# A change to a kernel

A Trainium2 kernel in Tile for eight cores. Each change is traced through the code before it is run; then its result is given, and at the end why.

## The inputs

From the reference program:

~~~python
D_MODEL = 1024
BATCH = 1
SEQ = 512
DEPTH = 2
N_A_LAYERS = DEPTH // 2
N_B_LAYERS = DEPTH - N_A_LAYERS
N_HEADS = 8
A_HEAD_DIM = 64
A_QK_WIDTH = N_HEADS * 2 * A_HEAD_DIM
A_V_WIDTH = N_HEADS * 2 * A_HEAD_DIM
B_GROUPS = ((128, 1), (512, 4), (2048, 16))
B_NUM_GROUPS = len(B_GROUPS)
B_HEAD_DIM = 64
B_QK_WIDTH = B_NUM_GROUPS * N_HEADS * B_HEAD_DIM
B_OUT_WIDTH = N_HEADS * B_HEAD_DIM
Q_BLOCK = 128
REL_BUCKETS = 32
REL_MAX_EXACT = 16
REL_MAX_DIST = 2048
MOE_GROUPS = 4
MOE_EXPERTS_PER_GROUP = 8
MOE_EXPERTS = MOE_GROUPS * MOE_EXPERTS_PER_GROUP
MOE_TOP_K = 2
MOE_HIDDEN = 512
MOE_BLOCK = 128
EPS = 1e-6
kernel_name = 'hybrid_yoco_diffattn_dilated_hmoe'
~~~

The reference program's inputs, by name, type and shape, before any split over the cores:

~~~text
x: bfloat16 [1, 512, 1024]
c: bfloat16 [1, 1024]
rel_bias: bfloat16 [32, 8]
ada_w: bfloat16 [2, 1024, 6144]
ada_b: bfloat16 [2, 6144]
norm_attn: bfloat16 [2, 1024]
norm_ffn: bfloat16 [2, 1024]
a_w_qkv: bfloat16 [1, 1024, 3072]
a_q_norm: bfloat16 [1, 64]
a_k_norm: bfloat16 [1, 64]
a_lambda: bfloat16 [1, 4, 64]
a_subln: bfloat16 [1, 128]
a_w_o: bfloat16 [1, 1024, 1024]
kv_norm: bfloat16 [1024]
kv_ada_w: bfloat16 [1024, 2048]
kv_ada_b: bfloat16 [2048]
kv_w: bfloat16 [1024, 3072]
kv_k_norm: bfloat16 [3, 64]
b_w_q: bfloat16 [1, 1024, 1536]
b_q_norm: bfloat16 [1, 3, 64]
b_w_o: bfloat16 [1, 512, 1024]
moe_w_group: bfloat16 [2, 1024, 4]
moe_b_group: bfloat16 [2, 4]
moe_w_expert: bfloat16 [2, 1024, 32]
moe_b_expert: bfloat16 [2, 32]
moe_w_gate: bfloat16 [2, 32, 1024, 512]
moe_w_up: bfloat16 [2, 32, 1024, 512]
moe_w_down: bfloat16 [2, 32, 512, 1024]
~~~

## The kernel

This version passes the check below. Parts that the changes do not touch are left out, as marked.

~~~python
import math
import numpy as np
import ml_dtypes
import concourse.bass as bass
import concourse.tile as tile
from concourse import mybir
BF = mybir.dt.bfloat16
F16 = mybir.dt.float16
F32 = mybir.dt.float32
AF = mybir.ActivationFunctionType
OP = mybir.AluOpType
AX = mybir.AxisListType.X
GROUPS = [list(range(8))]
EPS = 1e-6
NEG = -1.0e30
C = 128
def input_shard_spec():
    e = (None, ("core_a", "core_b", "hbm"), None, None)
    return {
        "rel_bias": (None, ("core_a", "core_b", "hbm")),
        "moe_w_gate": e,
        "moe_w_up": e,
        "moe_w_down": e,
    }
def _bucket(n):
    n = np.maximum(n, 0)
    nf = np.maximum(n, 1).astype(np.float32)
    large = 16 + (np.log(nf / np.float32(16)) / np.float32(math.log(2048 / 16)) * np.float32(16)).astype(np.int32)
    large = np.minimum(large, 31)
    return np.where(n < 16, n, large)
def _onehot():
    oh = np.zeros((33, 640 + 9 * 256), np.float32)
    def put(col, d, ok):
        oh[_bucket(np.array(d)) if ok else 32, col] = 1.0
# ... lines 35 to 46 left out
def kernel(tc, ins, outs, dbg=None):
    nc = tc.nc
    V, A, G, T, SP = nc.vector, nc.scalar, nc.gpsimd, nc.tensor, nc.sync
    pid = SP.partition_id()
    def sl(i, n=1):
        return bass.ds(pid * n, n) if i is None else i
# ... lines 53 to 59 left out
    NOH = 640 + 9 * 256
    bias_d = nc.dram_tensor("bias_scratch", [1, NOH], BF)
    from contextlib import ExitStack
    with ExitStack() as st:
        P1 = st.enter_context(tc.sbuf_pool(name="const", bufs=1))
        PP = st.enter_context(tc.psum_pool(name="ps", bufs=1))
        def ps(shape, dt=F32, name="psa"):
            return PP.tile(shape, dt, name=name, tag="a", bufs=4)
        def psw(shape, dt=F32, name="psw"):
            return PP.tile(shape, dt, name=name, tag="w", bufs=2)
        def sb(shape, dt, name, tag=None, bufs=None):
            kw = {}
            if tag is not None:
                kw["tag"] = tag
            if bufs is not None:
                kw["bufs"] = bufs
            return P1.tile(shape, dt, name=name, **kw)
        A.preload_act_table_set("natural_log_exp_and_others")
        def behind(i, *before):
            for b in before:
                tc.add_manual_dep(i.ins, b.ins.name, mybir.DependencyInfo(mybir.DependencyClass.NoSync, mybir.DependencyReason.DATA), reason="issue order")
        def gate(dma, after):
            if after is not None:
                tc.add_manual_dep(dma.ins, after.ins.name,
                                  mybir.DependencyInfo(mybir.DependencyClass.Sync, mybir.DependencyReason.DATA), reason="load window")
        craw = sb([128, 8], BF, "craw")
        A.dma_start(out=craw[:], in_=ins["c"][0].rearrange("(k p) -> p k", p=128))
        rb = sb([33, 1], BF, "rb")
        G.memset(rb[:], NEG)
        A.dma_start(out=rb[0:32, :], in_=ins["rel_bias"][:, :])
# ... lines 90 to 94 left out
        A.dma_start(out=cstb[:].rearrange("p a b -> p (a b)"), in_=cst_d[:, :])
        ohs = sb([33, NOH], BF, "ohs", tag="D")
        SP.dma_start(out=ohs[:], in_=oh_d[:, :])
        xtok = sb([128, 4, 1024], BF, "xtok", tag="A")
# ... lines 99 to 107 left out
        G.dma_start(out=vec[8:24, :], in_=ins["norm_attn"][:, :].rearrange("l (k p) -> (l k) p", p=128))
        lamt = sb([1, 4, 64], BF, "lamt")
        G.dma_start(out=lamt[:], in_=ins["a_lambda"][:, :, :])
# ... lines 111 to 113 left out
        ew = [[None] * 12, [None] * 12]
        def load_experts(L, lo, hi, after=None):
            for i in range(lo, hi):
                e, w = divmod(i, 3)
                src = ins[("moe_w_gate", "moe_w_up", "moe_w_down")[w]][L, e].rearrange("(k p) m -> p k m", p=128)
                t = sb([128, 4, 1024] if w == 2 else [128, 8, 512], BF, f"we{L}{i}", tag="w", bufs=9)
                gate(SP.dma_start(out=t[:], in_=src), after)
                ew[L][i] = t
        identb = cstb[:, 0, :]
        Jb = cstb[:, 1, :]
        Ub = cstb[:, 2, :]
        identf = sb([128, 128], F32, "identf")
# ... lines 126 to 128 left out
        iotah = sb([128, 128], F16, "iotah")
# ... lines 130 to 141 left out
        def rsqrt(out, in_, n, tmp):
            A.activation(tmp, in_, AF.Ln, scale=1.0 / n, bias=epst[0:in_.shape[0], :])
            A.activation(out, tmp, AF.Exp, scale=-0.5)
# ... lines 145 to 152 left out
        V.tensor_tensor(chl[:, :, 1], cact[:], chl[:, :, 0], op=OP.subtract)
        def modmat(pst, idx, wt, boff):
            for k in range(8):
                T.matmul(pst[:, idx, :], wt(k), chl[:, k, :], start=k == 0, stop=False)
            T.matmul(pst[:, idx, :], adb[0:1, boff:boff + 128], e10[:], start=False, stop=True)
        brow = sb([1, NOH], BF, "brow", tag="brow")
        strip0 = sb([128, 512], BF, "strip0")
# ... lines 160 to 192 left out
        adaR = [sb([128, 8, 512], BF, f"adaR{i}", tag="w", bufs=9) for i in range(3)]
        for dst, a0, n, src in ((0, 0, 512, ins["ada_w"][0].rearrange("(k p) m -> p k m", p=128)[:, :, bass.ds(pid * 512 + 2048, 512)]),
# ... lines 195 to 199 left out
            if dst > 0:
                tc.add_manual_dep(ld.ins, st0.ins.name, mybir.DependencyInfo(mybir.DependencyClass.NoSync, mybir.DependencyReason.DATA), reason="bias first")
# ... lines 202 to 204 left out
        wS = sb([128, 8, 576], F16, "wS")
        wBf = wS[:].bitcast(BF)
# ... lines 207 to 209 left out
        for g in range(9):
            src = bqv[:, g] if g < 3 else bkv[:, g - 3]
            gate(SP.dma_start(out=wB[:, :, g, :], in_=src[:, :, bass.ds(pid, 1), :].rearrange("p k h d -> p k (h d)")), mod0_i)
        xown = sb([64, 1024], BF, "xown", tag="hs")
# ... lines 214 to 219 left out
        for L in range(2):
# ... lines 221 to 225 left out
            gate(SP.dma_start(out=b[:, 4:36], in_=ins["moe_b_expert"][L:L + 1, :]), mod0_i)
            wr.append(w)
            rbias.append(b)
        load_experts(0, 0, 3, mod0_i)
        xT = sb([128, 8, 512], BF, "xT", tag="B")
        for jj in range(2):
            pt = [psw([128, 4, 2, 2, 128], BF, "xTp") for _ in range(1)]
            pt = pt[0]
            for k in range(8):
                for j in range(2):
                    T.transpose(pt[:, k // 2, k % 2, j, :], xtok[:, jj * 2 + j, k * 128:(k + 1) * 128], identb)
            src = pt[:].rearrange("p a b j t -> p (a b) (j t)")
            V.tensor_copy(xT[:, 0:4, jj * 256:(jj + 1) * 256], src[:, 0:4, :])
            A.copy(xT[:, 4:8, jj * 256:(jj + 1) * 256], src[:, 4:8, :])
        colv = sb([128, 64], F32, "colv")
        vps = ps([128, 64], BF, "vps")
        T.transpose(vps[:], vec[:], identb[0:64, 0:64])
        V.tensor_copy(colv[:, 8:24], vps[:, 8:24])
        V.tensor_copy(colv[:, 48:50], vps[:, 48:50])
        s0 = sb([128, 8], F32, "s0")
        s0_i = V.scalar_tensor_tensor(s0[:], M0[:, 8:16], 1.0, colv[:, 8:16], op0=OP.add, op1=OP.mult)
        wf = wqkv[:].rearrange("p k j d -> p k (j d)")
        shB = sb([128, 8, 128], F16, "shB", tag="pT", bufs=2)
        V.tensor_copy(shB[:], M0[:, 0:8].unsqueeze(2).to_broadcast([128, 8, 128]))
        bBp = psw([128, 384], F32, "bBp")
        for k in range(8):
            T.matmul(bBp[:], shB[:, k, :], wf[:, k, :], start=k == 0, stop=k == 7)
        bB = sb([128, 384], F32, "bB", tag="xr", bufs=2)
        A.copy(bB[:], bBp[:])
        whi = sb([128, 8, 384], F16, "whi", tag="C")
        wlo = sb([128, 8, 256], F16, "wlo", tag="F")
        qp = [ps([128, 384], F32, f"qp{j}") for j in range(4)]
        for k in range(8):
            A.activation(whi[:, k, :], wf[:, k, :], AF.Copy, scale=s0[:, k:k + 1])
            V.scalar_tensor_tensor(wlo[:, k, :], wf[:, k, 0:256], s0[:, k:k + 1], whi[:, k, 0:256], op0=OP.mult, op1=OP.subtract)
            for j in range(4):
                xk = xT[:, k, j * 128:(j + 1) * 128]
                T.matmul(qp[j][:], xk, whi[:, k, :], start=k == 0, stop=False, skip_group_check=True)
                T.matmul(qp[j][:, 0:256], xk, wlo[:, k, :], start=False, stop=k == 7, skip_group_check=True)
        vec2 = sb([64, 128], BF, "vec2")
        G.memset(vec2[:], 0.0)
        bq = ins["b_q_norm"]
        bk = ins["kv_k_norm"]
        for dst, src in ((vec2[50:51, :], ins["a_subln"][:, :]),
                         (vec2[24:40, :], ins["norm_ffn"][:, :].rearrange("l (k p) -> (l k) p", p=128)),
                         (vec2[40:48, :], ins["kv_norm"][:].rearrange("(k p) -> k p", p=128)),
                         (vec2[51:52, :].rearrange("o (g d) -> o g d", g=2), bq[:, 0:2, :]),
                         (vec2[52:53, :].rearrange("o (g d) -> o g d", g=2), bk[0:2, :].unsqueeze(0)),
                         (vec2[53:54, 64:128], bq[:, 2, :]),
                         (vec2[54:55, 64:128], bk[2:3, :])):
            gate(G.dma_start(out=dst, in_=src), s0_i)
        ssq = sb([128, 4], F32, "ssq")
        junk = sb([128, 1024], F32, "junk", tag="ST")
        for j in range(4):
            A.activation(junk[:], xtok[:, j, :], AF.Square, accum_out=ssq[:, j:j + 1])
        rst = sb([128, 4], F32, "rst")
        tmp4 = sb([128, 4], F32, "tmp4")
        rsqrt(rst[:], ssq[:], 1024, tmp4[:])
        gq0 = sb([128, 1], F32, "gq0")
        V.tensor_tensor(gq0[:], colv[:, 48:49], colv[:, 49:50], op=OP.mult)
        V.tensor_scalar(gq0[:], gq0[:], 0.125, None, op0=OP.mult)
        qk = sb([128, 4, 256], F32, "qk", tag="S")
        v32 = sb([128, 4, 128], F32, "v32", tag="sqx")
        v16 = sb([128, 2, 4, 128], F16, "v16", tag="v1")
        qkn = sb([128, 4, 256], F32, "qkn", tag="F")
        sq = sb([128, 4, 256], F32, "sq", tag="ST")
        sqs = sb([128, 4, 4], F32, "sqs")
        lnt = sb([128, 4, 4], F32, "lnt")
        rq = sb([128, 4, 4], F32, "rq")
        tqk = psw([128, 2, 512], F32, "tqk")
        qTh = sb([128, 512], F16, "qTh", tag="qTh")
        qTl = sb([128, 512], F16, "qTl", tag="qTl")
        kTh = sb([128, 512], F16, "kTh", tag="kTh")
        kTl = sb([128, 512], F16, "kTl", tag="kTl")
        for j in range(4):
            V.scalar_tensor_tensor(qk[:, j, :], qp[j][:, 0:256], rst[:, j:j + 1], bB[:, 0:256], op0=OP.mult, op1=OP.add)
            A.activation(sq[:, j, :], qk[:, j, :], AF.Square)
            V.tensor_reduce(sqs[:, j, :], sq[:, j, :].rearrange("p (a d) -> p a d", a=4), AX, OP.add)
            rsqrt(rq[:, j, :], sqs[:, j, :], 64, lnt[:, j, :])
            V.tensor_tensor(qkn[:, j, :].rearrange("p (a d) -> p a d", a=4), qk[:, j, :].rearrange("p (a d) -> p a d", a=4),
                            rq[:, j, :].unsqueeze(2).to_broadcast([128, 4, 64]), op=OP.mult)
            for i in range(2):
                last_t = T.transpose(tqk[:, i, j * 128:(j + 1) * 128], qkn[:, j, i * 128:(i + 1) * 128], identf[:])
            js = slice(j * 128, (j + 1) * 128)
            A.activation(qTh[:, js], tqk[:, 0, js], AF.Copy, scale=gq0[:])
            A.copy(kTh[:, js], tqk[:, 1, js])
            V.scalar_tensor_tensor(qTl[:, js], tqk[:, 0, js], gq0[:], qTh[:, js], op0=OP.mult, op1=OP.subtract)
            V.tensor_tensor(kTl[:, js], tqk[:, 1, js], kTh[:, js], op=OP.subtract)
        for j in range(4):
            V.scalar_tensor_tensor(v32[:, j, :], qp[j][:, 256:384], rst[:, j:j + 1], bB[:, 256:384], op0=OP.mult, op1=OP.add)
        A.copy(v16[:, 0, :, :], v32[:])
        G.tensor_tensor(v16[:, 1, :, :], v32[:], v16[:, 0, :, :], op=OP.subtract)
        modR = sb([128, 12], F32, "modR")
        MR = sb([128, 8, 12], F32, "MR")
        mpR = psw([128, 12, 2], F32, "mpR")
        with tc.issue_after(last_t.ins):
            for m in range(12):
                modmat(mpR, m, lambda k: adaR[m // 4][:, k, (m % 4) * 128:(m % 4 + 1) * 128], 256 + m * 128)
        V.tensor_reduce(modR[:], mpR[:], AX, OP.add)
        with tc.collective(replica_groups=GROUPS, shared_outs=[MR[:]], sems=1) as cc:
            inc = cc.remote_dma_broadcast_einops(MR[:], modR[:], remote_sem=cc.sems[0], repeat="R p v -> S p R v")
            cc.wait_inc(cc.sems[0], inc, acquire=[MR[:]])
        vps2 = ps([128, 64], BF, "vps2")
        T.transpose(vps2[:], vec2[:], identb[0:64, 0:64])
        V.tensor_copy(colv[:, 24:48], vps2[:, 24:48])
        V.tensor_copy(colv[:, 50:55], vps2[:, 50:55])
        gB = sb([128, 2], F32, "gB")
        V.tensor_tensor(gB[:], colv[:, 51:54:2], colv[:, 52:55:2], op=OP.mult)
        V.tensor_scalar(gB[:], gB[:], 0.125, None, op0=OP.mult)
        gsub = sb([128, 1], F32, "gsub")
        V.tensor_scalar(gsub[:], colv[:, 50:51], 0.8, None, op0=OP.mult)
        junk3 = sb([128, 128], F32, "junk3")
        nmx = sb([128, 8], F32, "nmx")
        lsum = sb([128, 8], F32, "lsum")
        of = sb([128, 4, 128], F32, "of", tag="rt")
        on = sb([128, 4, 128], F32, "on", tag="sqx")
        oss = sb([128, 4], F32, "oss")
        rr = sb([128, 8], F32, "rr")
        ro = sb([128, 4], F32, "ro")
        lno = sb([128, 4], F32, "lno")
        oTp = None
        for i in (3, 2, 1, 0):
            n = (i + 1) * 128
            p16 = sb([128, 2, 512], F16, "p16", tag="p16", bufs=2)
            lg = psw([128, 2, 512], F32, "lg")
            for c in range(2):
                T.matmul(lg[:, c, 0:n], Jb, strip0[:, (3 - i) * 128:512], start=True, stop=False, skip_group_check=True)
            for t, (a, b) in enumerate(((qTh, kTh), (qTh, kTl), (qTl, kTh))):
                for c in range(2):
                    T.matmul(lg[:, c, 0:n], a[c * 64:(c + 1) * 64, i * 128:(i + 1) * 128], b[c * 64:(c + 1) * 64, 0:n],
                             start=False, stop=t == 2, skip_group_check=True)
            V.reduce_max(nmx[:, 2 * i:2 * i + 2], lg[:, :, 0:n], axis=AX, negate=True)
            for c in range(2):
                u = i * 2 + c
                A.activation(p16[:, c, 0:n], lg[:, c, 0:n], AF.Exp, bias=nmx[:, u:u + 1], accum_out=lsum[:, u:u + 1])
            V.reciprocal(rr[:, 2 * i:2 * i + 2], lsum[:, 2 * i:2 * i + 2])
            V.tensor_scalar(rr[:, 2 * i + 1:2 * i + 2], rr[:, 2 * i + 1:2 * i + 2], nlam[:], None, op0=OP.mult)
            pT = sb([128, 2, 4, 128], F16, "pT", tag="pT", bufs=2)
            tp = ps([128, 2, 4, 128], F16, "tp")
            for c in range(2):
                for kt in range(i + 1):
                    T.transpose(tp[:, c, kt, :], p16[:, c, kt * 128:(kt + 1) * 128], identh[:])
            V.tensor_copy(pT[:, 0, 0:i + 1, :], tp[:, 0, 0:i + 1, :])
            A.copy(pT[:, 1, 0:i + 1, :], tp[:, 1, 0:i + 1, :])
            op = ps([128, 2, 128], F32, "op")
            for c in range(2):
                for kt in range(i + 1):
                    for hl_ in range(2):
                        T.matmul(op[:, c, :], pT[:, c, kt, :], v16[:, hl_, kt, :], start=kt == 0 and hl_ == 0, stop=kt == i and hl_ == 1)
            V.tensor_scalar(of[:, i, :], op[:, 0, :], rr[:, 2 * i:2 * i + 1], None, op0=OP.mult)
            V.scalar_tensor_tensor(of[:, i, :], op[:, 1, :], rr[:, 2 * i + 1:2 * i + 2], of[:, i, :], op0=OP.mult, op1=OP.add)
            A.activation(junk3[:], of[:, i, :], AF.Square, accum_out=oss[:, i:i + 1])
            rsqrt(ro[:, i:i + 1], oss[:, i:i + 1], 128, lno[:, i:i + 1])
            V.tensor_scalar(on[:, i, :], of[:, i, :], ro[:, i:i + 1], None, op0=OP.mult)
        oTp = ps([128, 512], F32, "oTp")
        for i in (3, 2, 1, 0):
            T.transpose(oTp[:, i * 128:(i + 1) * 128], on[:, i, :], identf[:])
        oT = sb([128, 8, 2, 64], F16, "oT", tag="oT")
        oTv = oTp[:].rearrange("p (s t) -> p s t", s=8)
        A.activation(oT[:, :, 0, :], oTv, AF.Copy, scale=gsub[:])
        V.scalar_tensor_tensor(oT[:, :, 1, :], oTv, gsub[:], oT[:, :, 0, :], op0=OP.mult, op1=OP.subtract)
        oR = sb([128, 8, 2, 64], F16, "oR", tag="oR")
        with tc.collective(replica_groups=GROUPS, shared_outs=[oR[:]], sems=1) as cc:
            inc = cc.remote_dma_broadcast_einops(oR[:].rearrange("p r h t -> p r (h t)"), oT[:].rearrange("p s h t -> p s (h t)"),
                                                 remote_sem=cc.sems[0], rearrange="R p S f -> S p R f")
            cc.wait_inc(cc.sems[0], inc, acquire=[oR[:]])
        xoT = sb([128, 8, 64], F32, "xoT")
        pt = ps([128, 8, 64], BF, "xoTp")
        for k in range(8):
            T.transpose(pt[:, k, :], xown[:, k * 128:(k + 1) * 128], identb[0:64, 0:64])
        V.tensor_copy(xoT[:], pt[:])
        mods = sb([128, 12, 8], F32, "mods")
        V.tensor_copy(mods[:, 0:4, :].rearrange("p v k -> p (v k)").rearrange("p (r m) -> p r m", r=8), MR[:, :, 0:4])
        V.tensor_copy(mods[:, 4:10, :].rearrange("p v k -> p (v k)").rearrange("p (r m) -> p r m", r=8), MR[:, :, 4:10])
        V.tensor_copy(mods[:, 10:12, :].rearrange("p v k -> p (v k)").rearrange("p (r m) -> p r m", r=8), MR[:, :, 10:12])
        sf = sb([128, 2, 8], F32, "sf")
        V.scalar_tensor_tensor(sf[:, 0, :], mods[:, 2, :], 1.0, colv[:, 24:32], op0=OP.add, op1=OP.mult)
        V.scalar_tensor_tensor(sf[:, 1, :], mods[:, 8, :], 1.0, colv[:, 32:40], op0=OP.add, op1=OP.mult)
        sB = sb([128, 2, 8], F32, "sB")
        V.scalar_tensor_tensor(sB[:, 0, :], mods[:, 5, :], 1.0, colv[:, 16:24], op0=OP.add, op1=OP.mult)
        V.scalar_tensor_tensor(sB[:, 1, :], mods[:, 11, :], 1.0, colv[:, 40:48], op0=OP.add, op1=OP.mult)
        sh16 = sb([128, 2, 8], F16, "sh16")
        V.tensor_copy(sh16[:, 0, :], mods[:, 4, :])
        V.tensor_copy(sh16[:, 1, :], mods[:, 10, :])
        def bc(ap, n):
            return ap.unsqueeze(2).to_broadcast([128, 8, n])
        def rnorm(xo, square=True):
            sqx = sb([128, 8, 64], BF, "sqx", tag="sqb")
            sp = ps([128, 64], F32, "sp")
            for k in range(0, 8, 2):
                i = A.activation(sqx[:, k:k + 2, :], xo[:, k:k + 2, :], AF.Square)
                if tables:
                    behind(i, tables[-1])
                for q in range(2):
                    T.matmul(sp[:], onesb[:], sqx[:, k + q, :], start=k + q == 0, stop=k + q == 7)
            t = sb([128, 64], F32, "lnx", tag="lnx")
            r = sb([128, 64], F32, "rx", tag="rx")
            rsqrt(r[:], sp[:], 1024, t[:])
            return r
        def wproj(name, oRt, wt, nk, parts, gcol, xin):
            xo = sb([128, 8, 64], F32, name, tag="xr", bufs=2)
            first = None
            for f2 in range(4):
                yp = ps([128, 2, 64], F32, "yp")
                for f in range(2):
                    for k in range(nk):
                        for q in range(parts):
                            i = T.matmul(yp[:, f, :], wt[:, k, (f2 * 2 + f) * 128:(f2 * 2 + f + 1) * 128], oRt(k, q), start=k == 0 and q == 0, stop=k == nk - 1 and q == parts - 1)
                            first = first or i
                for f in range(2):
                    ff = f2 * 2 + f
                    V.scalar_tensor_tensor(xo[:, ff, :], yp[:, f, :], gcol[:, ff:ff + 1], xin[:, ff, :], op0=OP.mult, op1=OP.add)
            return xo, first
        tables = []
        def moe(L, x1, before_experts):
            sh, sc = mods[:, (1, 7)[L], :], sf[:, L, :]
            gcol = mods[:, (3, 9)[L], :]
            gu = [psw([128, 2, 4, C], F32, f"gu{i}") for i in range(2)]
            xps = [ps([128, 4, C], F32, f"xp{i}") for i in range(2)]
            for i in range(2):
                V.memset(gu[i][:], 0.0)
                V.memset(xps[i][:], 0.0)
            r = rnorm(x1)
            ysend = sb([128, 4, 8, 2, 64], F16, "ysend", tag="C")
            G.memset(ysend[:], 0.0)
            h = sb([128, 8, 64], F32, "h", tag="sqx")
            xs = sb([128, 8, 64], F32, "xs", tag="rt")
            for g in range(4):
                V_ = G if g < 3 else V
                V_.tensor_tensor(xs[:, 2 * g:2 * g + 2, :], x1[:, 2 * g:2 * g + 2, :], sc[:, 2 * g:2 * g + 2].unsqueeze(2).to_broadcast([128, 2, 64]), op=OP.mult)
            hh = sb([128, 8, 64], F16, "hh", tag="hh")
            hl = sb([128, 8, 64], F16, "hl", tag="hl")
            hs = sb([64, 2, 512], BF, "hs", tag="hs")
            hall = sb([128, 2, 4, 512], BF, f"hall{L}", tag="A")
            for g in range(2):
                ks = slice(g * 4, g * 4 + 4)
                V.tensor_tensor(h[:, ks, :], xs[:, ks, :], r[:].unsqueeze(1).to_broadcast([128, 4, 64]), op=OP.mult)
                shb = sh[:, ks].unsqueeze(2).to_broadcast([128, 4, 64])
                V.tensor_tensor(hh[:, ks, :], h[:, ks, :], shb, op=OP.add)
                tp = ps([64, 4, 128], F16, "htp")
                for k in range(4):
                    T.transpose(tp[:, k, :], hh[:, g * 4 + k, :], identh[:])
                A.copy(hs[:, g, :], tp[:].rearrange("p a b -> p (a b)"))
            V.tensor_tensor(h[:], h[:], bc(sh, 64), op=OP.add)
            V.tensor_tensor(hl[:], h[:], hh[:], op=OP.subtract)
            rp = ps([64, 36], F32, "rp")
            T.matmul(rp[:], onesb[0:1, 0:64], rbias[L][:], start=True, stop=False)
            for k in range(8):
                T.matmul(rp[:], hh[:, k, :], wr[L][:, k, :], start=False, stop=False)
            for k in range(8):
                rp_i = T.matmul(rp[:], hl[:, k, :], wr[L][:, k, :], start=False, stop=k == 7)
            gm = sb([64, 2], F32, "gm", tag="gm")
            V.reduce_max(gm[:, 0:1], rp[:, 0:4], axis=AX)
            pen = sb([64, 4], F32, "pen", tag="pen")
            V.tensor_scalar(pen[:], rp[:, 0:4], gm[:, 0:1], NEG, op0=OP.is_lt, op1=OP.mult)
            em = sb([64, 32], F32, "em", tag="em")
            V.tensor_tensor(em[:].rearrange("p (g e) -> p g e", g=4), rp[:, 4:36].rearrange("p (g e) -> p g e", g=4),
                            pen[:].unsqueeze(2).to_broadcast([64, 4, 8]), op=OP.add)
            m8 = sb([64, 8], F32, "m8", tag="m8")
            V.max(m8[:], em[:])
# ... lines 486 to 490 left out
            ee = sb([64, 32], F32, "ee", tag="ee")
            e1 = A.activation(ee[:], em[:], AF.Exp, bias=nv1[:])
            e2 = A.activation(gj[:], rp[:, 0:4], AF.Exp, bias=gm[:, 1:2], accum_out=gs[:])
            tab1 = A.preload_act_table_set("silu_and_others")
# ... lines 495 to 502 left out
            gall = sb([128, 4, 4], F16, f"gall{L}")
            with tc.collective(replica_groups=GROUPS, shared_outs=[hall[:], gall[:]], sems=3) as cc:
                for g in range(2):
                    inc = cc.remote_dma_broadcast_einops(hall[:, g, :, :], hs[:, g, :], remote_sem=cc.sems[g], repeat="R (p c) f -> S (R p) c f", sizes=dict(c=4))
# ... lines 507 to 511 left out
            mk_i = V.tensor_scalar(mk[:], gall[:], 0.0, None, op0=OP.is_gt)
            pp = ps([128, 4, 4], F32, "pp")
            T.matmul(pp[:], Ub, mk[:], start=True, stop=False, skip_group_check=True)
            for c in range(3):
                T.matmul(pp[:, c + 1:4, :], onesb[:], mk[:, c:c + 1, :].to_broadcast([128, 3 - c, 4]), start=False, stop=c == 2, skip_group_check=True)
            pm = sb([128, 16], F32, "pm", tag="pm")
            V.scalar_tensor_tensor(pm[:], pp[:].rearrange("p c e -> p (c e)"), 1.0, mk[:].rearrange("p c e -> p (c e)"), op0=OP.add, op1=OP.mult)
            pc = ps([1, 4], F32, "pc")
            for c in range(4):
                T.matmul(pc[:], onesb[:, 0:1], mk[:, c, :], start=c == 0, stop=c == 3)
            wid = sb([1, 4], mybir.dt.int32, "wid", tag="wid")
            V.tensor_scalar(wid[:], pc[:], float(C), 32.0, op0=OP.min, op1=OP.max)
            most = sb([1, 1], mybir.dt.int32, "most", tag="most")
            V.tensor_reduce(most[:], pc[:], AX, OP.max)
            width = []
            _, vals = nc.values_load_multi_w_load_instructions(wid[0:1, 0:4], engines=[mybir.EngineType.PE], min_val=32, max_val=C,
                                                               skip_runtime_bounds_check_because="wid is clamped to 32..C")
            for e, v in enumerate(vals):
                reg = T.shape_register(4 * L + e)
                width.append((reg, T.move_shape([reg], [[(1, v)]])))
            def wide(e, out, lhsT, rhs, **kw):
                reg, mv = width[e]
                i = T.matmul(out.shape_from_register(reg), lhsT, rhs.shape_from_register(reg), **kw)
                tc.add_manual_dep(i.ins, mv.ins.name, mybir.DependencyInfo(mybir.DependencyClass.NoSync, mybir.DependencyReason.DATA), reason="width")
                return i
            S = sb([128, 4, 4, C], BF, "S", tag="S")
            for e in range(4):
                for c in range(4):
                    V.tensor_scalar(S[:, c, e, :], iotah[:, 0:C], pm[:, c * 4 + e:c * 4 + e + 1], None, op0=OP.is_equal)
            xe = sb([128, 8, 4, C], BF, f"xe{L}", tag="B")
            ST = sb([128, 4, 512], F16, "ST", tag="ST")
            ye = sb([128, 4, 1024], F16, "ye", tag="E")
            yr = sb([128, 4, 8, 128], F16, f"yr{L}", tag="D")
            for k in range(8):
                xp = (xps + [gu[1][:, 0], gu[1][:, 1]])[k % 4]
                for e in range(4):
                    for c in range(4):
                        wide(e, xp[:, e, :], hall[:, k // 4, c, (k % 4) * 128:(k % 4 + 1) * 128], S[:, c, e, :], start=c == 0, stop=c == 3)
                if k % 2 == 0:
                    V.tensor_copy(xe[:, k, :, :], xp[:])
                else:
                    A.copy(xe[:, k, :, :], xp[:])
            before_experts(mk_i)
            gp = ps([128, 4], F32, "gp")
            for e in range(4):
                for c in range(4):
                    T.matmul(gp[:, e:e + 1], S[:, c, e, :], gall[:, c, e:e + 1], start=c == 0, stop=c == 3)
            gw = sb([128, 4], F32, "gw", tag="gw")
            V.tensor_copy(gw[:], gp[:])
            cp = {f: gu[0][:, f, :, :].rearrange("p a b -> p (a b)") for f in range(2)}
            def gate_up(e):
                wg, wu, wd = ew[L][3 * e:3 * e + 3]
                for w, pst in ((wg, gu[e % 2][:, 0, :, :]), (wu, gu[e % 2][:, 1, :, :])):
                    for m in range(4):
                        for k in range(8):
                            i = wide(e, pst[:, m, :], w[:, k, m * 128:(m + 1) * 128], xe[:, k, e, :], start=k == 0, stop=k == 7)
                return i
            def hidden(e):
                sg = sb([128, 4, C], F32, "sg", tag="p16", bufs=2)
                silu_i.append(A.activation(sg[:], gu[e % 2][:, 0, :, :], AF.Silu))
                behind(silu_i[-1], tab1)
                hm = sb([128, 4, C], F16, "hm", tag="pT", bufs=2)
                V.tensor_tensor(hm[:], sg[:], gu[e % 2][:, 1, :, :], op=OP.mult)
                stp = ps([128, 4, 128], BF, "stp")
                for c in range(4):
                    T.transpose(stp[:, c, :], S[:, c, e, :], identb)
                A.copy(ST[:, e, :].rearrange("p (q c) -> p c q", c=4), stp[:])
                return hm
            def down(e, hm, before):
                wd = ew[L][3 * e + 2]
                yp = [ps([128, 512], F32, f"yep{hf}") for hf in range(2)]
                for hf in range(2):
                    for m in range(4):
                        i = T.matmul(yp[hf][:], hm[:, m, :], wd[:, m, hf * 512:(hf + 1) * 512], start=m == 0, stop=m == 3)
                        behind(i, before)
                A.activation(ye[:, e, 0:512], yp[0][:], AF.Copy, scale=gw[:, e:e + 1])
                V.tensor_scalar(ye[:, e, 512:1024], yp[1][:], gw[:, e:e + 1], None, op0=OP.mult)
                return i
            def combine(f, e, before):
                i = T.matmul(cp[f][:], ye[:, e, f * 128:(f + 1) * 128], ST[:, e, :], start=e == 0, stop=e == 3, skip_group_check=True)
                behind(i, before)
                return i
# ... lines 594 to 602 left out
            with tc.If(nc.values_load(most[0:1, 0:1], min_val=0, max_val=512) > C):
                def scratch(i, dt, n):
                    return ew[L][i][:].bitcast(dt).rearrange("p a b -> p (a b)")[:, 0:n]
# ... lines 606 to 615 left out
                with tc.For_i(0, 4, 1) as e:
# ... lines 617 to 648 left out
                    with tc.For_i(0, 4, 1) as f2:
                        for f in range(2):
                            c2 = bank[f].rearrange("p a b -> p (a b)")
                            for b in range(3):
                                T.matmul(c2, ye2[:, b, bass.ds(f2 * 256 + f * 128, 128)], ST2[:, b, :], start=b == 0, stop=b == 2)
                            dst = ysend[:, bass.ds(f2, 1), :, f, :]
                            V.tensor_tensor(dst, c2.rearrange("p (o s t) -> p o s t", o=1, s=8), dst, op=OP.add)
            for f in range(8):
                if f < 2:
                    combine(f, 3, last)
                else:
                    cp[f] = ps([128, 512], F32, "cp")[:]
                    for e in range(4):
                        combine(f, e, last)
                src = cp[f].rearrange("p (s t) -> p s t", s=8)
                dst = ysend[:, f // 2, :, f % 2, :]
                evac = V.tensor_tensor(dst, src, dst, op=OP.add)
                evac0 = evac if f == 0 else evac0
            with tc.collective(replica_groups=GROUPS, shared_outs=[yr[:]], sems=4) as cc:
                for g in range(4):
                    inc = cc.remote_dma_broadcast_einops(yr[:, g, :, :], ysend[:, g, :, :, :].rearrange("p s f t -> p s (f t)"),
                                                         remote_sem=cc.sems[g], rearrange="R p S f -> S p R f")
                for g in range(4):
                    cc.wait_inc(cc.sems[g], inc, acquire=[yr[:, g, :, :]])
            tab2 = A.preload_act_table_set("natural_log_exp_and_others")
            behind(tab2, *silu_i)
            gate(tab2, evac0)
            tables.append(tab2)
            xo = sb([128, 8, 64], F32, f"x2_{L}", tag="xr", bufs=2)
            for g in range(4):
                sp = ps([128, 2, 64], F32, "ysum")
                for rk in range(8):
                    T.matmul(sp[:].rearrange("p f t -> p (f t)"), identh[:], yr[:, g, rk, :], start=rk == 0, stop=rk == 7)
                for q in range(2):
                    f = 2 * g + q
                    V.scalar_tensor_tensor(xo[:, f, :], sp[:, q, :], gcol[:, f:f + 1], x1[:, f, :], op0=OP.mult, op1=OP.add)
            return xo
        brow1 = sb([1, 576], F16, "brow1")
        bp1 = psw([1, 1024], F32, "bp1")
        for (a, b, o, s) in ((0, 192, 0, 0), (192, 576, 512, 1)):
            for k in range(8):
                T.matmul(bp1[:, o:o + b - a], sh16[:, s, k:k + 1], wBf[:, k, a:b], start=k == 0, stop=k == 7)
        V.tensor_copy(brow1[:, 0:192], bp1[:, 0:192])
        V.tensor_copy(brow1[:, 192:576], bp1[:, 512:896])
        for k in range(8):
            A.activation(wS[:, k, 0:192], wBf[:, k, 0:192], AF.Copy, scale=sB[:, 0, k:k + 1])
            V.tensor_scalar(wS[:, k, 192:576], wBf[:, k, 192:576], sB[:, 1, k:k + 1], None, op0=OP.mult)
        x1, x1_i = wproj("x1", lambda k, q: oR[:, k, q, :], wo0, 8, 2, mods[:, 0, :], xoT)
        load_experts(0, 3, 5, x1_i)
        if dbg:
            dbg("x1", x1[:])
        def mid0(after):
            load_experts(0, 5, 9, after)
            load_experts(0, 9, 12, after)
        x2 = moe(0, x1, mid0)
        if dbg:
            dbg("x2", x2[:])
        r = rnorm(x2)
        n16 = sb([128, 8, 64], F16, "n16", tag="hh")
        xn = sb([128, 2, 4, 8, 64], F16, "xn", tag="A")
        for g in range(2):
            V.tensor_tensor(n16[:, g * 4:g * 4 + 4, :], x2[:, g * 4:g * 4 + 4, :], r[:].unsqueeze(1).to_broadcast([128, 4, 64]), op=OP.mult)
        with tc.collective(replica_groups=GROUPS, shared_outs=[xn[:]], sems=2) as cc:
            for g in range(2):
                inc = cc.remote_dma_broadcast_einops(xn[:, g], n16[:, g * 4:g * 4 + 4, :], remote_sem=cc.sems[g], repeat="R p k f -> S p k R f")
# ... lines 714 to 721 left out
        rq1 = sb([128, 4, 6], F32, "rq1")
        qa = [ps([128, 384], F32, f"qa{j}") for j in range(4)]
        va = [psw([128, 2, 512], F32, f"va{j}") for j in range(2)]
        for k in range(8):
            for j in range(4):
                qa_i = T.matmul(qa[j][:], xnv[:, k, j::4], wS[:, k, 0:384], start=k == 0, stop=False)
            if k == 4:
                gate(SP.dma_start(out=wo1[:], in_=ins["b_w_o"][0].rearrange("(a c) m -> a c m", c=4)), qa_i)
                load_experts(1, 0, 5, qa_i)
        for j in range(4):
            T.matmul(qa[j][:], onesh[:], brow1[:, 0:384], start=False, stop=True)
        for j in range(4):
            for k in range(8):
                T.matmul(va[j // 2][:, j % 2, 0:192], xnv[:, k, j::4], wS[:, k, 384:576], start=k == 0, stop=False)
            T.matmul(va[j // 2][:, j % 2, 0:192], onesh[:], brow1[:, 384:576], start=False, stop=True)
            sq1 = sb([128, 384], F32, "sq1", tag="p16", bufs=2)
            A.activation(sq1[:], qa[j][:], AF.Square)
            V.tensor_reduce(ss1[:, j, :], sq1[:].rearrange("p (a d) -> p a d", a=6), AX, OP.add)
            rsqrt(rq1[:, j, :], ss1[:, j, :], 64, ln1[:, j, :])
            V.tensor_tensor(n1[:, j, :].rearrange("p (a d) -> p a d", a=6), qa[j][:].rearrange("p (a d) -> p a d", a=6),
                            rq1[:, j, :].unsqueeze(2).to_broadcast([128, 6, 64]), op=OP.mult)
        for i in range(2):
            A.copy(v1[:, 2 * i:2 * i + 2, :], va[i][:, :, 0:192])
        tA = psw([128, 2, 512], F16, "tA")
        tB = psw([128, 2, 512], F16, "tB")
# ... lines 747 to 819 left out
~~~

## The check

Each version is built for the chip and then run in the instruction-level simulator with its race detector on. The run must end, and the outputs must be finite and agree with the reference within bounds. A version can fail by a data race, a semaphore race, a deadlock, NaN or inf, wrong values, a read of memory that it has not written, or a refusal by the build. The simulator fills memory that was never written with NaN and refuses most reads of bytes that still belong to an earlier tile. Tile gives a tile its slot at its first write; tiles of one tag take their slots in the order in which the code first writes them, while other ready work may be reordered; a deadlock over slots is found when the kernel is built. The race detector takes semaphore waits and drains, with what follows from them, as order. Queue order serves between TensorE's matmuls and transposes, except in the row-tile case below; on another engine it does not order a compute instruction's write after an earlier compute instruction's read, whatever the distance. It also counts as data races, when nothing orders them, two engines on one PSUM bank and 32-partition quadrant, reads included; two matmuls from different row tiles of one tiling mode into one bank and quadrant; and two Pool instructions in which different Q7 cores both read or both write the same 16 partitions, the cores being counted from each operand's start partition. A wait on an engine's compute instruction covers its earlier compute instructions. Most reads of SBUF or PSUM bytes last written under another tensor's name are refused, padding included.

## Change 1, to the kernel above

~~~diff
--- before.py
+++ after.py
@@ -248,20 +248,24 @@
         shB = sb([128, 8, 128], F16, "shB", tag="pT", bufs=2)
         V.tensor_copy(shB[:], M0[:, 0:8].unsqueeze(2).to_broadcast([128, 8, 128]))
         bBp = psw([128, 384], F32, "bBp")
-        for k in range(8):
-            T.matmul(bBp[:], shB[:, k, :], wf[:, k, :], start=k == 0, stop=k == 7)
         bB = sb([128, 384], F32, "bB", tag="xr", bufs=2)
-        A.copy(bB[:], bBp[:])
         whi = sb([128, 8, 384], F16, "whi", tag="C")
         wlo = sb([128, 8, 256], F16, "wlo", tag="F")
         qp = [ps([128, 384], F32, f"qp{j}") for j in range(4)]
         for k in range(8):
-            A.activation(whi[:, k, :], wf[:, k, :], AF.Copy, scale=s0[:, k:k + 1])
+            whi_i = A.activation(whi[:, k, :], wf[:, k, :], AF.Copy, scale=s0[:, k:k + 1])
             V.scalar_tensor_tensor(wlo[:, k, :], wf[:, k, 0:256], s0[:, k:k + 1], whi[:, k, 0:256], op0=OP.mult, op1=OP.subtract)
             for j in range(4):
                 xk = xT[:, k, j * 128:(j + 1) * 128]
                 T.matmul(qp[j][:], xk, whi[:, k, :], start=k == 0, stop=False, skip_group_check=True)
-                T.matmul(qp[j][:, 0:256], xk, wlo[:, k, :], start=False, stop=k == 7, skip_group_check=True)
+                qp_i = T.matmul(qp[j][:, 0:256], xk, wlo[:, k, :], start=False, stop=k == 7, skip_group_check=True)
+            if k == 3:
+                for q in range(8):
+                    i = T.matmul(bBp[:], shB[:, q, :], wf[:, q, :], start=q == 0, stop=q == 7)
+                    behind(i, qp_i)
+                    qp_i = i
+                bB_mm = i
+        A.copy(bB[:], bBp[:])
         vec2 = sb([64, 128], BF, "vec2")
         G.memset(vec2[:], 0.0)
         bq = ins["b_q_norm"]
@@ -277,7 +281,7 @@
         ssq = sb([128, 4], F32, "ssq")
         junk = sb([128, 1024], F32, "junk", tag="ST")
         for j in range(4):
-            A.activation(junk[:], xtok[:, j, :], AF.Square, accum_out=ssq[:, j:j + 1])
+            behind(A.activation(junk[:], xtok[:, j, :], AF.Square, accum_out=ssq[:, j:j + 1]), whi_i)
         rst = sb([128, 4], F32, "rst")
         tmp4 = sb([128, 4], F32, "tmp4")
         rsqrt(rst[:], ssq[:], 1024, tmp4[:])
@@ -292,7 +296,10 @@
         sqs = sb([128, 4, 4], F32, "sqs")
         lnt = sb([128, 4, 4], F32, "lnt")
         rq = sb([128, 4, 4], F32, "rq")
-        tqk = psw([128, 2, 512], F32, "tqk")
+        tqk = [psw([128, 2, 512], F32, f"tqk{i}") for i in range(2)]
+        modR = sb([128, 12], F32, "modR")
+        MR = sb([128, 8, 12], F32, "MR")
+        mpR = None
         qTh = sb([128, 512], F16, "qTh", tag="qTh")
         qTl = sb([128, 512], F16, "qTl", tag="qTl")
         kTh = sb([128, 512], F16, "kTh", tag="kTh")
@@ -302,25 +309,29 @@
             A.activation(sq[:, j, :], qk[:, j, :], AF.Square)
             V.tensor_reduce(sqs[:, j, :], sq[:, j, :].rearrange("p (a d) -> p a d", a=4), AX, OP.add)
             rsqrt(rq[:, j, :], sqs[:, j, :], 64, lnt[:, j, :])
-            V.tensor_tensor(qkn[:, j, :].rearrange("p (a d) -> p a d", a=4), qk[:, j, :].rearrange("p (a d) -> p a d", a=4),
+            G.tensor_tensor(qkn[:, j, :].rearrange("p (a d) -> p a d", a=4), qk[:, j, :].rearrange("p (a d) -> p a d", a=4),
                             rq[:, j, :].unsqueeze(2).to_broadcast([128, 4, 64]), op=OP.mult)
+            tj = tqk[j // 2][:, j % 2, 0:256].rearrange("p (i t) -> p i t", i=2)
             for i in range(2):
-                last_t = T.transpose(tqk[:, i, j * 128:(j + 1) * 128], qkn[:, j, i * 128:(i + 1) * 128], identf[:])
+                last_t = T.transpose(tj[:, i, :], qkn[:, j, i * 128:(i + 1) * 128], identf[:])
             js = slice(j * 128, (j + 1) * 128)
-            A.activation(qTh[:, js], tqk[:, 0, js], AF.Copy, scale=gq0[:])
-            A.copy(kTh[:, js], tqk[:, 1, js])
-            V.scalar_tensor_tensor(qTl[:, js], tqk[:, 0, js], gq0[:], qTh[:, js], op0=OP.mult, op1=OP.subtract)
-            V.tensor_tensor(kTl[:, js], tqk[:, 1, js], kTh[:, js], op=OP.subtract)
+            A.activation(qTh[:, js], tj[:, 0, :], AF.Copy, scale=gq0[:])
+            A.copy(kTh[:, js], tj[:, 1, :])
+            V.scalar_tensor_tensor(qTl[:, js], tj[:, 0, :], gq0[:], qTh[:, js], op0=OP.mult, op1=OP.subtract)
+            V.tensor_tensor(kTl[:, js], tj[:, 1, :], kTh[:, js], op=OP.subtract)
+            if j == 0:
+                V.scalar_tensor_tensor(v32[:, j, :], qp[j][:, 256:384], rst[:, j:j + 1], bB[:, 256:384], op0=OP.mult, op1=OP.add)
+                mpR = ps([128, 12, 2], F32, "mpR")
+            if j < 3:
+                with tc.issue_after((qp_i if j == 0 else last_j).ins):
+                    for m in ((0, 1, 2, 3, 4), (5, 6, 7, 8), (9, 10, 11))[j]:
+                        modmat(mpR, m, lambda k: adaR[m // 4][:, k, (m % 4) * 128:(m % 4 + 1) * 128], 256 + m * 128)
+            last_j = last_t
         for j in range(4):
-            V.scalar_tensor_tensor(v32[:, j, :], qp[j][:, 256:384], rst[:, j:j + 1], bB[:, 256:384], op0=OP.mult, op1=OP.add)
-        A.copy(v16[:, 0, :, :], v32[:])
-        G.tensor_tensor(v16[:, 1, :, :], v32[:], v16[:, 0, :, :], op=OP.subtract)
-        modR = sb([128, 12], F32, "modR")
-        MR = sb([128, 8, 12], F32, "MR")
-        mpR = psw([128, 12, 2], F32, "mpR")
-        with tc.issue_after(last_t.ins):
-            for m in range(12):
-                modmat(mpR, m, lambda k: adaR[m // 4][:, k, (m % 4) * 128:(m % 4 + 1) * 128], 256 + m * 128)
+            if j:
+                V.scalar_tensor_tensor(v32[:, j, :], qp[j][:, 256:384], rst[:, j:j + 1], bB[:, 256:384], op0=OP.mult, op1=OP.add)
+            A.copy(v16[:, 0, j, :], v32[:, j, :])
+            G.tensor_tensor(v16[:, 1, j, :], v32[:, j, :], v16[:, 0, j, :], op=OP.subtract)
         V.tensor_reduce(modR[:], mpR[:], AX, OP.add)
         with tc.collective(replica_groups=GROUPS, shared_outs=[MR[:]], sems=1) as cc:
             inc = cc.remote_dma_broadcast_einops(MR[:], modR[:], remote_sem=cc.sems[0], repeat="R p v -> S p R v")
@@ -344,10 +355,10 @@
         ro = sb([128, 4], F32, "ro")
         lno = sb([128, 4], F32, "lno")
         oTp = None
-        for i in (3, 2, 1, 0):
+        for i in range(4):
             n = (i + 1) * 128
             p16 = sb([128, 2, 512], F16, "p16", tag="p16", bufs=2)
-            lg = psw([128, 2, 512], F32, "lg")
+            lg = ps([128, 2, n], F32, "lg") if i < 2 else psw([128, 2, 512], F32, "lg")
             for c in range(2):
                 T.matmul(lg[:, c, 0:n], Jb, strip0[:, (3 - i) * 128:512], start=True, stop=False, skip_group_check=True)
             for t, (a, b) in enumerate(((qTh, kTh), (qTh, kTl), (qTl, kTh))):
@@ -378,7 +389,7 @@
             rsqrt(ro[:, i:i + 1], oss[:, i:i + 1], 128, lno[:, i:i + 1])
             V.tensor_scalar(on[:, i, :], of[:, i, :], ro[:, i:i + 1], None, op0=OP.mult)
         oTp = ps([128, 512], F32, "oTp")
-        for i in (3, 2, 1, 0):
+        for i in range(4):
             T.transpose(oTp[:, i * 128:(i + 1) * 128], on[:, i, :], identf[:])
         oT = sb([128, 8, 2, 64], F16, "oT", tag="oT")
         oTv = oTp[:].rearrange("p (s t) -> p s t", s=8)
@@ -537,7 +548,7 @@
             S = sb([128, 4, 4, C], BF, "S", tag="S")
             for e in range(4):
                 for c in range(4):
-                    V.tensor_scalar(S[:, c, e, :], iotah[:, 0:C], pm[:, c * 4 + e:c * 4 + e + 1], None, op0=OP.is_equal)
+                    (G if e == 3 else V).tensor_scalar(S[:, c, e, :], iotah[:, 0:C], pm[:, c * 4 + e:c * 4 + e + 1], None, op0=OP.is_equal)
             xe = sb([128, 8, 4, C], BF, f"xe{L}", tag="B")
             ST = sb([128, 4, 512], F16, "ST", tag="ST")
             ye = sb([128, 4, 1024], F16, "ye", tag="E")
~~~

### Trace

1. The hunks, in order.
 - bBp matmuls (tag w) move inside the k loop after k==3, chained with `behind`; `A.copy(bB[:], bBp[:])` moves after the loop.
 - The junk activations (tag ST) are queued behind the last `whi` one.
 - `tqk` becomes two psw tiles; modR and MR tiles are created earlier.
 - qkn multiply moves to G; q/k transposes of block j go to `tj` in `tqk[j // 2][:, j % 2]`; `mpR` moves from tag w to tag a and its matmuls are split over j = 0, 1, 2; v32/v16 go block by block.
 - The attention loop ascends, and `lg` for i < 2 becomes `ps([128, 2, n])`, tag a.
 - The oTp transposes ascend.
 - The e == 3 part of S moves to G.

2. Does bBp in the middle of the open qp groups disturb them? The four qp tiles are four tag-a slots of one bank each; bBp is tag w. Its `start=q == 0` clears bits of its own bank only. At k=3 `qp_i` is the j=3 wlo matmul; each bBp matmul is placed behind the one before, and k=4 rebinds `qp_i`. After the loop `qp_i` is the k=7, j=3 matmul. bB is written by `A.copy` before v32 and qk read it. The groups are undisturbed.

3. Can `behind(..., whi_i)` make a cycle? The junk activations read xtok and follow whi k=7 on the same engine; whi needs wf and s0 only. Nothing in that chain needs ssq, so no cycle forms.

4. Slots of tag w (2 slots of 2 banks: [128, 2, 512] F32 is 4096 bytes). First writes run xTp, xTp, bBp, tqk[0], tqk[1]. bBp is freed by the bB copy. tqk[0] is first written by j=0's transposes and tqk[1] by j=2's; neither slot waits on something behind it. lg for i=2 and i=3 follow, after the reads of tqk[0] and tqk[1] end. No deadlock here.

5. qp[0..3] fill them, so `mpR` needs one of them to be released, and qp[0] will do. Its readers are qk j=0 and `v32[:, j, :]` at `if j == 0`, both written ahead of mpR. Their needs are rst, bB and qp, all finished without mpR. The j=0 modmats follow `qp_i`, j=1 follows the transposes of j=0, j=2 those of j=1, since `last_j = last_t` comes after. m covers 0–4, 5–8, 9–11, twelve in all. Each modmat's start clears bits of the mpR bank while earlier columns are complete, and data stays. `V.tensor_reduce(modR[:], mpR[:], AX, OP.add)` therefore finds all 24 columns written.

6. Are the tqk reads sound? Block j uses columns 0:256 of bank j%2, viewed as [128, 2, 128]; j=0 and j=1 land in two banks of tqk[0]. Every column read in `tj` was written by the two transposes of that j. Scalar and Vector reads of the bank belong to one tensor, which the framework orders. This closes.

7. Is G allowed for qkn and v16? Operands qk, rq, qkn, v32 and v16 are all SBUF, starting at partition 0, so each Q7 core stays on its own 16 partitions. No PSUM operand reaches G. For j = 0..3 v16's two planes are fully written before use.

8. The lg change. Old: `psw([128, 2, 512], F32)`, where c=0 and c=1 start 2048 bytes apart, so each has its own bank. New at i=0: n=128, tile [128, 2, 128] F32, 1024 bytes; c=0 is bytes 0–511, c=1 bytes 512–1023, one bank. At i=1: n=256, 2048 bytes, again one bank for both. At i=2 and i=3 psw keeps two banks. The size fits a slot; the question is what sharing the bank does.

9. Bits, at i=0. `T.matmul(lg[:, c, 0:n], Jb, strip0[...], start=True, stop=False, skip_group_check=True)` runs for c=0, setting bits of columns 0:128, then for c=1, whose start clears the bits of the whole 2 KiB bank on all four quadrants. The Trainium skill's PSUM page states this: a second first matmul in the same bank and quadrant makes the earlier group's next matmul overwrite. Then t=0, c=0 with `start=False` finds clear bits and overwrites the strip product. The bias, and the mask carried by it, is lost for c=0 of i=0 and i=1. `skip_group_check=True` means no group check in the simulator stops this. That alone gives wrong values.

10. Row tiles, at the same lines. The t loop issues, for c = 0 and 1, `a[c * 64:(c + 1) * 64, i * 128:(i + 1) * 128]` against `b[c * 64:(c + 1) * 64, 0:n]`. K is 64; c=0 starts at partition 0 and c=1 at 64, so the two use different row tiles of the 64-row tiling. The outputs cover partitions 0–127, so all four quadrants. At i=0, t=0: c=0 writes bank X columns 0:128, c=1 follows at once into bank X columns 128:256; t=1 and t=2 alternate the same way. Does anything order them? Both are on TensorE with no semaphore between; queue order does not serve across row tiles. The Trainium skill's PSUM page says different row tiles may not access one bank at once, and such pairs collide. The framework gives two TensorE writes queue order only. In the old code the two banks kept these apart, so this is a new conflict.

11. Remaining places. In i=2 and i=3 the c tiles sit in separate banks. Transposes on p16 use K=128. oTp writes all four column blocks in either order, no accumulation. S on G: iotah, pm and S are SBUF, partition start 0, and the e==3 slice is disjoint from V's slices. These close.

12. Weighing. Two faults sit in lg for i = 0 and 1: the bank clear, which shows only in compared outputs, and row tiles 0 and 64 writing one bank and quadrant unordered, which the race detector meets while the attention runs. The second holds on every schedule and comes first. The forecast is a data race on the lg bank, with wrong values behind it.

Verdict before the run: it fails with a data race (chance of passing: 3 in 100).

### Result

The version failed with a data race.

~~~text
concourse.bass_interp.WorkerRaceCondition: Worker process crashed during simulation: 1 (exit code 1), 2 (exit code 1), 3 (exit code 1), 4 (exit code 1), 5 (exit code 1), 6 (exit code 1), 7 (exit code 1), 8 (exit code 1)
Worker 1 raised bass_rust.PsumBankConflict: PSUM bank conflict (core 0): PE WRITE(lg_644) and the earlier PE WRITE(lg_644) both use PSUM bank 2, partitions 0-31, and nothing orders them: the earlier instruction is PE instruction #435 and engine PE is only synchronized with PE instructions through #359. PSUM collision: two Tensor Engine matmuls from different row tiles (stationary operands at SBUF partitions 0 and 64, tiling mode 64x128) write the same PSUM bank quadrant (partitions 0-127 and 0-127) without ordering. The PE array runs different row tiles of one tiling mode concurrently; on trn2 [cut]
Prior Instruction I-647 :  PE Matmult wait:S[Activation_88]>=44 out=[dt.float32@lg_644_set:[[256, 128], [1, 128]]] in=[dt.float16@kTh_449_set:[[512, 64], [1, 128]], dt.float16@qTh_447_set:[[512, 64], [1, 128]]] start_tensor_calc=False stop_tensor_calc=False tile_size=(64, 128) tile_position=(0, 0) ldweights=False  layer=timed_kernel
Current Instruction I-648 :  PE Matmult out=[dt.float32@lg_644_set+128:[[256, 128], [1, 128]]] in=[dt.float16@kTh_449_set+32768:[[512, 64], [1, 128]], dt.float16@qTh_447_set+32768:[[512, 64], [1, 128]]] start_tensor_calc=False stop_tensor_calc=False tile_size=(64, 128) tile_position=(64, 0) ldweights=False  layer=timed_kernel
Prior Instruction Traceback:
File "kernel.py", line 366, in kernel
T.matmul(lg[:, c, 0:n], a[c * 64:(c + 1) * 64, i * 128:(i + 1) * 128], b[c * 64:(c + 1) * 64, 0:n],
~~~

## Trying a fix

Step 10 found this: PE I-647 and I-648 write lg_644 at offsets 0 and 128, bank 2, from row tiles 0 and 64. Separate one-bank tag-a tiles per c cure that and step 9's bit clear; i=2 and i=3 already use two banks.

~~~diff
--- before.py
+++ after.py
@@ -359,15 +359,19 @@
             n = (i + 1) * 128
             p16 = sb([128, 2, 512], F16, "p16", tag="p16", bufs=2)
-            lg = ps([128, 2, n], F32, "lg") if i < 2 else psw([128, 2, 512], F32, "lg")
+            if i < 2:
+                lg = [ps([128, n], F32, f"lg{c}")[:] for c in range(2)]
+            else:
+                lgw = psw([128, 2, 512], F32, "lg")
+                lg = [lgw[:, c, 0:n] for c in range(2)]
             for c in range(2):
-                T.matmul(lg[:, c, 0:n], Jb, strip0[:, (3 - i) * 128:512], start=True, stop=False, skip_group_check=True)
+                T.matmul(lg[c], Jb, strip0[:, (3 - i) * 128:512], start=True, stop=False, skip_group_check=True)
             for t, (a, b) in enumerate(((qTh, kTh), (qTh, kTl), (qTl, kTh))):
                 for c in range(2):
-                    T.matmul(lg[:, c, 0:n], a[c * 64:(c + 1) * 64, i * 128:(i + 1) * 128], b[c * 64:(c + 1) * 64, 0:n],
+                    T.matmul(lg[c], a[c * 64:(c + 1) * 64, i * 128:(i + 1) * 128], b[c * 64:(c + 1) * 64, 0:n],
                              start=False, stop=t == 2, skip_group_check=True)
-            V.reduce_max(nmx[:, 2 * i:2 * i + 2], lg[:, :, 0:n], axis=AX, negate=True)
             for c in range(2):
                 u = i * 2 + c
-                A.activation(p16[:, c, 0:n], lg[:, c, 0:n], AF.Exp, bias=nmx[:, u:u + 1], accum_out=lsum[:, u:u + 1])
+                V.reduce_max(nmx[:, u:u + 1], lg[c], axis=AX, negate=True)
+                A.activation(p16[:, c, 0:n], lg[c], AF.Exp, bias=nmx[:, u:u + 1], accum_out=lsum[:, u:u + 1])
             V.reciprocal(rr[:, 2 * i:2 * i + 2], lsum[:, 2 * i:2 * i + 2])
             V.tensor_scalar(rr[:, 2 * i + 1:2 * i + 2], rr[:, 2 * i + 1:2 * i + 2], nlam[:], None, op0=OP.mult)
~~~

Each c now has its own bank, so the two row tiles never share one and each start clears only its own group's bits. Tag a carries one more tile per step for i < 2: two lg tiles, tp and op fit its four slots, and each earlier holder is released by readers written ahead. PSUM stays at eight banks. The remaining risk is a fault later in the run, such as the Pool writes of S, that the first stop hid. Chance of passing: 86 in 100.

The patched version passed the check.

The pass confirms that separate banks for c=0 and c=1 remove the conflict; it does not show the patched version on a chip. The patch cures the fault and writes no explicit wait; the second `lg` tile still has to wait for a free tag-a slot. It keeps `lg` for i < 2 in tag a, at the price of two tag-a slots and of a split `V.reduce_max`, for i=2 and i=3 too. Using `psw` for every i would also separate the banks, but gives up that move. No hunk was tested alone.

## Why change 1 failed

The rule that decides is the Trainium skill's PSUM page: matmuls from different row tiles of one tiling mode may not write one bank and quadrant unordered. Before the change, `psw([128, 2, 512], F32, "lg")` protected these lines by starting c=0 and c=1 2048 bytes apart.

A chip would be harmed: the page measured collision errors between row tiles, and wrong sums at narrow widths. The shared bank would also lose c=0's strip product to c=1's `start=True` (not run).

The trace in hindsight. Step 10 decided it, and its question whether anything orders the two writes is settled by the message. Step 8's sizes recount: 1024 bytes at i=0 and 2048 at i=1, one bank each, against 4096 bytes in two banks before.

Step 9's cleared bits are sound by the PSUM page but were never seen in a run, because the detector stopped first.

The pass bears out the closings of steps 4 and 5 on slots as far as the build and a full simulated run, now with two `lg` tiles in tag a at i=0 and at i=1. Steps 7 and 11 closed the Pool work of qkn, v16 and S, and the full run reported no race there.

To carry over. When a PSUM tile is shrunk or moved to a smaller tag, recompute which bank each slice starts in, and check whether matmuls with stationary operands at different start partitions, or several open groups with `start=True`, now share that bank in a 32-partition quadrant.
